# A change to a kernel

A Trainium2 kernel in Tile. Each change is traced through the code before it is run; then its result is given, and at the end why.

## The inputs

From the reference program:

~~~python
D_MODEL = 1024
BATCH = 1
SEQ = 1024
DEPTH = 1
DEC_BATCH = 8
DEC_SEQ = 1
PAST_LEN = 8192
PAGE_SIZE = 128
D_A = D_MODEL
CHUNK = 128
N_GROUPS_A = D_A // CHUNK
GD_A = D_A // N_GROUPS_A
D_B = D_MODEL
POOL_WINDOWS = (2, 4, 8, 16)
N_GROUPS_B = len(POOL_WINDOWS)
GD_B = D_B // N_GROUPS_B
POOL_BUF = max(POOL_WINDOWS) - 1
PLE_DIM = 256
EPS = 1e-6
SPLITS = (D_A, 2 * D_A, 3 * D_A, 3 * D_A + D_B, 3 * D_A + 2 * D_B, 3 * D_A + 2 * D_B + D_MODEL)
D_IN = 3 * D_A + 2 * D_B + 2 * D_MODEL
kernel_name = "gated_chunk_gmlp_pool_hybrid_step"
_drawn_inputs = setup_inputs
def setup_inputs(seed: int = 0) -> dict:
    key = jax.random.key(seed)
    ks = jax.random.split(key, 32)
    f32 = jnp.float32
    nrm = lambda k, shape, s: jax.random.normal(k, shape, f32) * s
    return {
        "x_prompt": nrm(ks[0], (BATCH, SEQ, D_MODEL), 1.0),
        "x_sample": nrm(ks[1], (DEC_BATCH, DEC_SEQ, D_MODEL), 1.0),
        "state_pool": nrm(ks[2], (DEPTH, DEC_BATCH, POOL_BUF, D_B), 1.0),
        "p_prompt": nrm(ks[3], (DEPTH, BATCH, SEQ, PLE_DIM), 1.0),
        "p_sample": nrm(ks[4], (DEPTH, DEC_BATCH, DEC_SEQ, PLE_DIM), 1.0),
        "pre_g": 1.0 + nrm(ks[5], (DEPTH, D_MODEL), 0.02),
        "w_in": nrm(ks[6], (DEPTH, D_MODEL, D_IN), D_MODEL ** -0.5),
        "ln_g": 1.0 + nrm(ks[7], (DEPTH, D_A), 0.02),
        "ln_b": nrm(ks[8], (DEPTH, D_A), 0.02),
        "w_s": nrm(ks[9], (DEPTH, N_GROUPS_A, CHUNK, CHUNK), CHUNK ** -0.5),
        "b_s": 1.0 + nrm(ks[10], (DEPTH, N_GROUPS_A, CHUNK), 0.02),
        "w_pool": nrm(ks[11], (DEPTH, N_GROUPS_B, GD_B, GD_B), GD_B ** -0.5),
        "pool_scale": 1.0 + nrm(ks[12], (DEPTH, D_B), 0.02),
        "w_pa": nrm(ks[13], (DEPTH, D_A, D_MODEL), D_A ** -0.5),
        "w_pb": nrm(ks[14], (DEPTH, D_B, D_MODEL), D_B ** -0.5),
        "w_out": nrm(ks[15], (DEPTH, D_MODEL, D_MODEL), D_MODEL ** -0.5),
        "post_g": 1.0 + nrm(ks[16], (DEPTH, D_MODEL), 0.02),
        "w_ple": nrm(ks[17], (DEPTH, PLE_DIM, D_MODEL), PLE_DIM ** -0.5),
        "w_pg": nrm(ks[18], (DEPTH, D_MODEL, D_MODEL), D_MODEL ** -0.5),
        "ple_in_g": 1.0 + nrm(ks[19], (DEPTH, D_MODEL), 0.02),
        "ple_out_g": 1.0 + nrm(ks[20], (DEPTH, D_MODEL), 0.02),
    }
def setup_inputs(seed=0):
    import zlib
    import numpy as np
    out = dict(_drawn_inputs(seed))
    spreads = {}
    factors = {'ln_g': 8.01,
     'ln_b': 8.462,
     'b_s': 33.898,
     'pool_scale': 23.579,
     'post_g': 13.128,
     'ple_in_g': 29.597,
     'ple_out_g': 19.795}
    for name, (base, spread) in spreads.items():
        noise = np.random.default_rng([zlib.crc32(name.encode()), seed]).standard_normal(out[name].shape)
        drawn = base * np.exp(spread * noise) if base else spread * noise
        out[name] = __import__('jax').numpy.asarray(drawn.astype(out[name].dtype))
    for name, factor in factors.items():
        out[name] = (out[name] * factor).astype(out[name].dtype)
    return out
~~~

## The kernel

This version passes the check below. Lines that stand in the diff are not repeated here, as marked.

~~~python
from contextlib import ExitStack
import concourse.bass as bass
import concourse.tile as tile
from concourse import mybir
from concourse._compat import with_exitstack
from concourse.masks import make_identity
F32 = mybir.dt.float32
F32R = mybir.dt.float32r
BF16 = mybir.dt.bfloat16
AF = mybir.ActivationFunctionType
ALU = mybir.AluOpType
P = 128
D = 1024
NB = D // P
SEQ = 1024
NS = 8
T = SEQ + NS
NJ = 3
JW = T // NJ
HALF = 512
EPS = 1e-6
POOL_BUF = 15
WINDOWS = (2, 4, 8, 16)
PLE = 256
SLOTS = 52
U0, V0, ZA0, XB0, ZB0, GA0, GB0 = (i * D for i in range(7))
@with_exitstack
def tile_hybrid_step(
    ctx: ExitStack,
    tc: tile.TileContext,
    x_prompt, x_sample, state_pool, p_prompt, p_sample, pre_g, w_in, ln_g, ln_b,
    w_s, b_s, w_pool, pool_scale, w_pa, w_pb, w_out, post_g, w_ple, w_pg,
    ple_in_g, ple_out_g,
    y_prompt, y_sample, o_chunk_v, o_pool, o_schunk_v, o_spool,
):
    nc = tc.nc
    cpool = ctx.enter_context(tc.tile_pool(name="consts", bufs=1))
    spool = ctx.enter_context(tc.tile_pool(name="slots", bufs=SLOTS))
    small = ctx.enter_context(tc.tile_pool(name="small", bufs=48))
    psum = ctx.enter_context(tc.tile_pool(name="psum", bufs=8, space=bass.MemoryType.PSUM))
    x_prompt, p_prompt, y_prompt = x_prompt[0], p_prompt[0, 0], y_prompt[0]
    x_sample, p_sample, y_sample = x_sample[:, 0], p_sample[0, :, 0], y_sample[:, 0]
    w_in, w_pa, w_pb, w_out, w_ple, w_pg = w_in[0], w_pa[0], w_pb[0], w_out[0], w_ple[0], w_pg[0]
    w_s, b_s, w_pool, state = w_s[0], b_s[0], w_pool[0], state_pool[0]
    n_name = [0]
    def slot(name, shape=(P, T), dt=F32):
        n_name[0] += 1
        return spool.tile(list(shape), dt, tag="slot", name=f"{name}_{n_name[0]}", bufs=SLOTS,
                          padded_shape=None)
    def sm(name):
        n_name[0] += 1
        return small.tile([P, 1], F32, tag="sm", name=f"{name}_{n_name[0]}")
    def bank(name):
        n_name[0] += 1
        return psum.tile([P, 512], F32, tag="bank", name=f"{name}_{n_name[0]}")
    f32 = lambda ap: ap.bitcast(F32)
    def split(src, hi, lo):
        nc.scalar.activation(out=hi, in_=src, func=AF.Copy)
        nc.vector.tensor_tensor(out=lo, in0=src, in1=f32(hi), op=ALU.subtract)
    def dma(out, in_):
        nc.sync.dma_start(out=out, in_=in_)
    ident = cpool.tile([P, P], F32, tag="ident", name="ident")
    make_identity(nc, ident)
    mhalf = cpool.tile([P, 1], F32, tag="mhalf", name="mhalf")
    nc.gpsimd.memset(mhalf, -0.5)
    rc = cpool.tile([P, POOL_BUF], F32, tag="rc", name="rc")
    for j in range(POOL_BUF):
        nc.gpsimd.memset(rc[:, j : j + 1], 1.0 / (j + 1))
    junk = cpool.tile([P, D], BF16, tag="junk", name="junk")
    def rstd(parts, n=P):
        t = sm("ms")
        if len(parts) == 2:
            s = sm("ss")
            nc.gpsimd.tensor_tensor(out=s[:n], in0=parts[0][:n], in1=parts[1][:n], op=ALU.add)
        else:
            s = parts[0]
        nc.gpsimd.tensor_scalar(out=t[:n], in0=s[:n], scalar1=1.0 / D, scalar2=EPS,
                                op0=ALU.mult, op1=ALU.add)
        r = sm("rstd")
        nc.gpsimd.tensor_tensor(out=r[:n], in0=t[:n], in1=mhalf[:n], op=ALU.pow)
        return r
    def square_sum(src, n=P):
        s = sm("ssq")
        nc.scalar.activation(out=junk[:n, : src.shape[1]], in_=src, func=AF.Square, accum_out=s[:n])
        return s
    class Moving:
# ... lines 87 to 101 stand in the diff
        for k in range(w.nk):
            wh, wl = w.at(n, k)
            nc.tensor.matmul(ps, hi(k), wh, start=k == 0, stop=False)
            nc.tensor.matmul(ps, hi(k), wl, start=False, stop=False)
            nc.tensor.matmul(ps, lo(k), wh, start=False, stop=k == w.nk - 1)
    def sample_matmul(st, w, n):
        ps = bank("sps")
        for k in range(w.nk):
            wh, wl = w.at(n, k)
            nc.tensor.matmul(ps, st[:, k, :], wh, start=k == 0, stop=False)
            nc.tensor.matmul(ps, st[:, k, :], wl, start=False, stop=k == w.nk - 1)
        low = slot("slow", (P, HALF))
        nc.scalar.activation(out=low[:NS, :], in_=ps[32 : 32 + NS, :], func=AF.Copy)
        full = slot("sfull", (P, HALF))
        nc.vector.tensor_tensor(out=full[:NS, :], in0=ps[:NS, :], in1=low[:NS, :], op=ALU.add)
        return full
    def transposed_split(ps, gain, hi, lo):
        if gain is None:
            nc.scalar.activation(out=hi, in_=ps, func=AF.Copy)
            nc.vector.tensor_tensor(out=lo, in0=ps, in1=f32(hi), op=ALU.subtract)
        else:
            nc.scalar.activation(out=hi, in_=ps, func=AF.Copy, scale=gain)
            nc.vector.scalar_tensor_tensor(out=lo, in0=ps, scalar=gain, in1=f32(hi),
                                           op0=ALU.mult, op1=ALU.subtract)
    def transpose_pair(srcs, hi, lo, t0, gains, nk):
        n = len(srcs) * P
        for k2 in range(0, nk, 2):
            ps = bank("pst")
            for kk in range(2):
                for i, s in enumerate(srcs):
                    o = kk * n + i * P
                    nc.tensor.transpose(ps[:, o : o + P], s[:, (k2 + kk) * P : (k2 + kk + 1) * P], ident)
            for kk in range(2):
                k = k2 + kk
                transposed_split(ps[:, kk * n : (kk + 1) * n], gains[k],
                                 hi[k][:, t0 : t0 + n], lo[k][:, t0 : t0 + n])
    def sample_stationary(src, gains, nk):
        st = slot("sst", (P, nk, P), F32R)
        nc.gpsimd.memset(f32(st), 0.0)
        for k4 in range(0, nk, 4):
            m = min(4, nk - k4)
            ps = bank("psst")
            for kk in range(m):
                nc.tensor.transpose(ps[:, kk * P : (kk + 1) * P],
                                    src[:, (k4 + kk) * P : (k4 + kk + 1) * P], ident)
            for kk in range(m):
# ... lines 148 to 207 stand in the diff
        nm = sm("nmean")
        nc.gpsimd.tensor_scalar(out=nm[:n], in0=s[:n], scalar1=-1.0 / D, scalar2=None, op0=ALU.mult)
        ssq = sm("vssq")
        nc.scalar.activation(out=junk[:n], in_=v[:n], func=AF.Square, bias=nm[:n], accum_out=ssq[:n])
        r = rstd([ssq], n)
        nc.vector.tensor_scalar(out=v[:n], in0=v[:n], scalar1=nm[:n], scalar2=r[:n],
# ... lines 214 to 249 stand in the diff
        for n in range(2):
            full = sample_matmul(xst, wv, n)
            s = sm("svs")
            nc.scalar.activation(out=v[:NS, n * HALF : (n + 1) * HALF], in_=full[:NS, :],
                                 func=AF.Gelu_apprx_tanh, accum_out=s[:NS])
# ... lines 255 to 260 stand in the diff
                             start=True, stop=True)
# ... lines 262 to 295 stand in the diff
            self.src, self.nk, self.rhs, self.done = src, nk, rhs, done
    def start_load(u):
        u.raw = slot("wraw", (P, u.nk, P))
        dma(u.raw, u.src.rearrange("(k p) m -> p k m", p=P))
    def start_split(u):
        u.hi = slot("whi", (P, u.nk, P), F32R)
        u.lo = slot("wlo", (P, u.nk, P), F32R)
        split(u.raw, u.hi, u.lo)
    def products(u):
        hi, lo = u.rhs()
        ps = [bank("acc") for _ in range(NJ)]
        for k in range(u.nk):
            for i, (w, x) in enumerate(((u.hi, hi), (u.hi, lo), (u.lo, hi))):
                for j in range(NJ):
                    nc.tensor.matmul(ps[j][:, :JW], w[:, k, :], x[k][:, j * JW : (j + 1) * JW],
                                     start=k == 0 and i == 0, stop=k == u.nk - 1 and i == 2)
        return [p[:, :JW] for p in ps]
    def js(t, j):
        return t[:, j * JW : (j + 1) * JW]
    def activated(ps, func, name):
        t = slot(name)
        for j in range(NJ):
            nc.scalar.activation(out=js(t, j), in_=ps[j], func=func)
        return t
    def mul(out, a, b):
        nc.vector.tensor_tensor(out=out, in0=a, in1=b, op=ALU.mult)
    def split_tile(src, name):
        hi, lo = slot(name + "h", dt=F32R), slot(name + "l", dt=F32R)
        split(src, hi, lo)
        return hi, lo
    x_rhs = lambda: (xh, xl)
    inp = lambda c0, b: w_in[:, c0 + b * P : c0 + (b + 1) * P]
    gates = {}
    ya_h, ya_l = [None] * NB, [None] * NB
    yb_h, yb_l = [None] * NB, [None] * NB
    m1 = [None] * NB
    def do_u(b):
        def done(ps):
            gates["u", b] = activated(ps, AF.Gelu_apprx_tanh, "u")
        return Unit(inp(U0, b), NB, x_rhs, done)
    def do_za(b):
        def done(ps):
            z = activated(ps, AF.Silu, "za")
            g = gates.pop(("u", b))
            mul(g, g, z)
            mul(g, g, smix[b])
            ya_h[b], ya_l[b] = split_tile(g, "ya")
        return Unit(inp(ZA0, b), NB, x_rhs, done)
    def do_gate(c0, b, key):
        def done(ps):
            gates[key, b] = activated(ps, AF.Sigmoid, key)
        return Unit(inp(c0, b), NB, x_rhs, done)
    def do_pa(b):
        def done(ps):
            m1[b] = gates.pop(("ga", b))
            for j in range(NJ):
                mul(js(m1[b], j), ps[j], js(m1[b], j))
# ... lines 353 to 358 stand in the diff
            levels = w.bit_length() - 1
            if b == 0:
                st = slot("state", (P, D))
                dma(st[: NS * POOL_BUF], state.rearrange("b r d -> (b r) d"))
                state_sb["s"] = st
                state_sb["tail"] = slot("tail", (P, D))
            if b % 2 == 0:
                m = small.tile([P, NS], F32, tag="mask", name=f"mask{b}", bufs=2)
                nc.gpsimd.memset(m, 1.0)
                nc.gpsimd.affine_select(out=m, in_=m, pattern=[[-POOL_BUF, NS]], compare_op=ALU.is_ge,
                                        fill=0.0, base=w - 1 - POOL_BUF, channel_multiplier=1)
                nc.gpsimd.affine_select(out=m, in_=m, pattern=[[POOL_BUF, NS]], compare_op=ALU.is_ge,
                                        fill=0.0, base=POOL_BUF - 1, channel_multiplier=-1)
                state_sb["m"] = m
            x = activated(ps, AF.Copy, "xb")
            n = NS * POOL_BUF
# ... lines 375 to 383 stand in the diff
            for lev in range(levels):
                d = 1 << lev
                o = free.pop(0)
                nc.vector.tensor_tensor(out=o[:, d:SEQ], in0=s[:, d:SEQ], in1=s[:, : SEQ - d], op=ALU.add)
                nc.gpsimd.tensor_copy(out=o[:, :d], in_=s[:, :d])
                if s is not x:
                    free.append(s)
                s = o
            nc.vector.tensor_tensor(out=s[:, SEQ:T], in0=sp[:, :NS], in1=x[:, SEQ:T], op=ALU.add)
            fix = small.tile([P, POOL_BUF], F32, tag="fix", name=f"fix{b}", bufs=2)
            nc.vector.tensor_tensor(out=fix[:, : w - 1], in0=s[:, : w - 1], in1=rc[:, : w - 1], op=ALU.mult)
            nc.vector.scalar_tensor_tensor(out=s, in0=s, scalar=1.0 / w, in1=x,
                                           op0=ALU.mult, op1=ALU.subtract)
# ... lines 397 to 406 stand in the diff
            gates["zb", b] = activated(ps, AF.Silu, "zb")
        return Unit(inp(ZB0, b), NB, x_rhs, done)
    def do_mix(b):
        g, half = divmod(b, 2)
# ... lines 411 to 430 stand in the diff
    for b in range(NB):
# ... lines 432 to 568 stand in the diff
_OUTS = [((1, 1024, 1024), 'float32'), ((8, 1, 1024), 'float32'), ((1, 1, 128, 1024), 'float32'),
         ((1, 1, 15, 1024), 'float32'), ((1, 8, 1, 1024), 'float32'), ((1, 8, 15, 1024), 'float32')]
def kernel(**inputs):
    import numpy as _np
    import concourse.bacc as _bacc
    import concourse.tile as _tile
    from concourse import mybir as _mybir
    from concourse.bass_utils import run_bass_kernel_spmd as _run
    nc = _bacc.Bacc("TRN2", target_bir_lowering=False, num_devices=1, dynamic_dma_scratch_size=1024)
    arrays, args = {}, []
    for name in _INS:
        a = _np.ascontiguousarray(inputs[name])
        arrays[f"in_{name}_dram"] = a
        args.append(nc.dram_tensor(f"in_{name}_dram", a.shape, _mybir.dt.from_np(a.dtype), kind="ExternalInput").ap())
# ... lines 583 to 589 stand in the diff
~~~

## The check

Each version is built for the chip and then run in the instruction-level simulator with its race detector on. The run must end, and the outputs must be finite and agree with the reference within bounds. A version can fail by a data race, a semaphore race, a deadlock, NaN or inf, wrong values, a read of memory that it has not written, or a refusal by the build. The simulator fills memory that was never written with NaN and refuses most reads of bytes that still belong to an earlier tile. Tile gives a tile its slot at its first write; tiles of one tag take their slots in the order in which the code first writes them, while other ready work may be reordered; a deadlock over slots is found when the kernel is built.

## Change 1, to the kernel above

~~~diff
--- before.py
+++ after.py
@@ -87,15 +87,20 @@
         def __init__(self, src, nk, name):
             self.src, self.nk, self.name = src, nk, name
             self.raw, self.hi, self.lo = {}, {}, {}
-        def load(self, n):
+        def fetch(self, n):
             for kk in range(self.nk // 2):
-                r = slot(f"{self.name}raw", (P, 2, HALF))
+                r = self.raw[n, kk] = slot(f"{self.name}raw", (P, 2, HALF))
                 dma(r, self.src[kk * 2 * P : (kk + 1) * 2 * P, n * HALF : (n + 1) * HALF]
                     .rearrange("(k p) m -> p k m", p=P))
+        def cut(self, n):
+            for kk in range(self.nk // 2):
                 hi = slot(f"{self.name}hi", (P, 2, HALF), F32R)
                 lo = slot(f"{self.name}lo", (P, 2, HALF), F32R)
-                split(r, hi, lo)
+                split(self.raw.pop((n, kk)), hi, lo)
                 self.hi[n, kk], self.lo[n, kk] = hi, lo
+        def drop(self, n):
+            for kk in range(self.nk // 2):
+                del self.hi[n, kk], self.lo[n, kk]
         def at(self, n, k):
             return self.hi[n, k // 2][:, k % 2, :], self.lo[n, k // 2][:, k % 2, :]
     def token_matmul(ps, hi, lo, w, n):
@@ -148,60 +153,57 @@
                 transposed_split(ps[:, kk * P : kk * P + NS], gains[k4 + kk],
                                  st[:, k4 + kk, :NS], st[:, k4 + kk, 32 : 32 + NS])
         return st
-    def normed(src_dram, n=P):
+    def loaded(src_dram, n=P):
         xt = slot("x", (P, D))
         if n < P:
             nc.gpsimd.memset(xt, 0.0)
         dma(xt[:n], src_dram)
+        return xt
+    def norm(xt, n=P):
         r = rstd([square_sum(xt[:n], n)], n)
         nc.vector.tensor_scalar_mul(xt[:n], xt[:n], r[:n])
-        return xt
+    def x_pair(pair):
+        return [loaded(x_prompt[t * P : (t + 1) * P, :]) for t in (2 * pair, 2 * pair + 1)]
+    xts = {0: x_pair(0)}
     vecs = cpool.tile([P, P], F32, tag="vecs", name="vecs")
     nc.gpsimd.memset(vecs, 0.0)
-    for i, v in enumerate((pre_g, ple_in_g, pool_scale)):
+    for i, v in enumerate((pre_g, pool_scale)):
         dma(vecs[i * NB : (i + 1) * NB, :], v[0].rearrange("(k p) -> k p", p=P))
-    first = [normed(x_prompt[t * P : (t + 1) * P, :]) for t in range(2)]
     wv = Moving(w_in[:, V0 : V0 + D], NB, "wv")
+    wv.fetch(0)
+    xts[1] = x_pair(1)
+    for xt in xts[0]:
+        norm(xt)
     vps = bank("vecs")
     nc.tensor.transpose(vps[:, :P], vecs, ident)
-    gvec = cpool.tile([P, 3 * NB], F32, tag="gvec", name="gvec")
-    nc.vector.tensor_copy(gvec, vps[:, : 3 * NB])
+    gvec = cpool.tile([P, 2 * NB], F32, tag="gvec", name="gvec")
+    nc.vector.tensor_copy(gvec, vps[:, : 2 * NB])
     col = lambda i, k: gvec[:, i * NB + k : i * NB + k + 1]
     pre_cols = [col(0, k) for k in range(NB)]
-    ple_cols = [col(1, k) for k in range(NB)]
     xh = [slot("xh", dt=F32R) for _ in range(NB)]
     xl = [slot("xl", dt=F32R) for _ in range(NB)]
-    transpose_pair(first, xh, xl, 0, pre_cols, NB)
-    wv.load(0)
-    wv.load(1)
-    def spatial_weights():
-        ws = slot("ws", (P, NB, P))
-        dma(ws, w_s.rearrange("h t s -> t h s"))
-        w00 = cpool.tile([P, NB], F32, tag="w00", name="w00")
-        dma(w00, w_s[:, 0, 0].partition_broadcast(P))
+    def x_transposed(pair):
+        transpose_pair(xts.pop(pair), xh, xl, 2 * pair * P, pre_cols, NB)
+    def row_broadcast(src, name):
+        t = slot(name, (P, D))
+        dma(t, src.partition_broadcast(P))
+        return t
+    def spatial_weights(ws, w00):
         diag = cpool.tile([P, NB, NS], F32, tag="diag", name="diag")
         for h in range(NB):
             nc.gpsimd.tensor_scalar(out=diag[:, h, :], in0=ident[:, :NS], scalar1=w00[:, h : h + 1],
                                     scalar2=None, op0=ALU.mult)
         nc.gpsimd.affine_select(out=ws, in_=ws, pattern=[[0, NB], [-1, P]], compare_op=ALU.is_ge,
                                 fill=0.0, base=0, channel_multiplier=1)
-        wh = slot("wsh", (P, NB, P), F32R)
-        wl = slot("wsl", (P, NB, P), F32R)
+        tiles = []
         for h4 in range(0, NB, 4):
+            w = slot("wst", (P, 4, 2, P), F32R)
             ps = bank("psw")
             for i in range(4):
                 nc.tensor.transpose(ps[:, i * P : (i + 1) * P], ws[:, h4 + i, :], ident)
-            split(ps.rearrange("p (h t) -> p h t", t=P), wh[:, h4 : h4 + 4, :], wl[:, h4 : h4 + 4, :])
-        return wh, wl, diag
-    def row_broadcast(src, name):
-        t = slot(name, (P, D))
-        dma(t, src.partition_broadcast(P))
-        return t
-    lng = row_broadcast(ln_g[0], "lng")
-    lnb = row_broadcast(ln_b[0], "lnb")
-    bsb = row_broadcast(b_s.rearrange("h t -> (h t)"), "bsb")
-    smix = None
-    wsh = wsl = diag = None
+            split(ps.rearrange("p (h t) -> p h t", t=P), w[:, :, 0, :], w[:, :, 1, :])
+            tiles.append(w)
+        return tiles, diag
     def layernorm(v, sums, n=P):
         s = sm("vsum")
         nc.gpsimd.tensor_tensor(out=s[:n], in0=sums[0][:n], in1=sums[1][:n], op=ALU.add)
@@ -214,36 +216,40 @@
                                 op0=ALU.add, op1=ALU.mult)
         nc.vector.tensor_tensor(out=v[:n], in0=v[:n], in1=lng[:n], op=ALU.mult)
         nc.vector.tensor_tensor(out=v[:n], in0=v[:n], in1=lnb[:n], op=ALU.add)
-    def v_half(t, n, v, sums):
+    vt, vsums, vhi = {}, {}, {}
+    def v_half(t, n):
+        if n == 0:
+            vt[t], vsums[t] = slot("v", (P, D), F32R), []
         ps = bank("v")
         cols = slice(t * P, (t + 1) * P)
         token_matmul(ps, lambda k: xh[k][:, cols], lambda k: xl[k][:, cols], wv, n)
         s = sm("vs")
-        nc.scalar.activation(out=v[:, n * HALF : (n + 1) * HALF], in_=ps, func=AF.Gelu_apprx_tanh,
-                             accum_out=s)
-        sums.append(s)
-    def v_finish(t, v, sums):
-        layernorm(v, sums)
+        nc.scalar.activation(out=f32(vt[t])[:, n * HALF : (n + 1) * HALF], in_=ps,
+                             func=AF.Gelu_apprx_tanh, accum_out=s)
+        vsums[t].append(s)
+    def v_finish(t):
+        v = f32(vt[t])
+        layernorm(v, vsums[t])
         if t == NB - 1:
             dma(o_chunk_v[0, 0], v)
-        hi = slot("vh", (P, D), F32R)
-        lo = slot("vl", (P, D), F32R)
-        split(v, hi, lo)
-        return hi, lo
-    def spatial(t, hi, lo):
-        for h4 in range(0, NB, 4):
-            ps = bank("mix")
-            for h in range(h4, h4 + 4):
-                o = ps[:, (h - h4) * P : (h - h4 + 1) * P]
-                c = slice(h * P, (h + 1) * P)
-                nc.tensor.matmul(o, hi[:, c], wsh[:, h, :], start=True, stop=False)
-                nc.tensor.matmul(o, hi[:, c], wsl[:, h, :], start=False, stop=False)
-                nc.tensor.matmul(o, lo[:, c], wsh[:, h, :], start=False, stop=True)
-            for h in range(h4, h4 + 4):
-                nc.vector.tensor_tensor(out=smix[h][:, t * P : (t + 1) * P],
-                                        in0=ps[:, (h - h4) * P : (h - h4 + 1) * P],
-                                        in1=bsb[:, h * P : (h + 1) * P], op=ALU.add)
-    def sample_v(xst):
+        vhi[t] = slot("vh", (P, D), F32R)
+        split(v, vhi[t], vt[t])
+    def spatial(pair):
+        for h in range(NB):
+            w = wst[h // 4][:, h % 4]
+            ps = bank("mix").rearrange("p (t c s) -> p t c s", t=2, c=2)
+            c = slice(h * P, (h + 1) * P)
+            for i in range(2):
+                t = 2 * pair + i
+                nc.tensor.matmul(ps[:, i], vhi[t][:, c], w, start=True, stop=False)
+                nc.tensor.matmul(ps[:, i, 0], vt[t][:, c], w[:, 0], start=False, stop=True)
+            o = smix[h][:, 2 * pair * P : (2 * pair + 2) * P].rearrange("p (t s) -> p t s", t=2)
+            nc.vector.tensor_tensor(out=o, in0=ps[:, :, 0], op=ALU.add,
+                                    in1=bsb[:, c].unsqueeze(1).to_broadcast([P, 2, P]))
+            nc.vector.tensor_tensor(out=o, in0=ps[:, :, 1], in1=o, op=ALU.add)
+        for t in (2 * pair, 2 * pair + 1):
+            del vt[t], vhi[t]
+    def sample_v():
         v = slot("sv", (P, D))
         nc.gpsimd.memset(v, 0.0)
         sums = []
@@ -255,6 +261,8 @@
             sums.append(s)
         layernorm(v, sums, NS)
         dma(o_schunk_v[0, :, 0], v[:NS])
+        return v
+    def sample_spatial(v):
         ps = bank("smix")
         for h in range(NB):
             nc.tensor.matmul(ps[:, h * NS : (h + 1) * NS], v[:, h * P : (h + 1) * P], diag[:, h, :],
@@ -262,34 +270,61 @@
         for h in range(NB):
             nc.vector.tensor_scalar(out=smix[h][:, SEQ:T], in0=ps[:, h * NS : (h + 1) * NS],
                                     scalar1=bsb[:, h * P : h * P + 1], scalar2=None, op0=ALU.add)
-    waiting = []
-    sample_x = normed(x_sample, NS)
-    xst = None
-    for pair in range(NB // 2):
-        toks = (2 * pair, 2 * pair + 1)
-        vs = [(slot("v", (P, D)), []) for _ in toks]
-        if pair == 0:
-            nxt = [normed(x_prompt[t * P : (t + 1) * P, :]) for t in (2, 3)]
-        for t, (v, sums) in zip(toks, vs):
-            v_half(t, 0, v, sums)
-        if pair < NB // 2 - 1:
-            transpose_pair(nxt, xh, xl, (2 * pair + 2) * P, pre_cols, NB)
-            if pair < NB // 2 - 2:
-                nxt = [normed(x_prompt[t * P : (t + 1) * P, :]) for t in (2 * pair + 4, 2 * pair + 5)]
-        if pair == 0:
-            wsh, wsl, diag = spatial_weights()
-            smix = [slot("smix") for _ in range(NB)]
-            xst = sample_stationary(sample_x, pre_cols, NB)
-            for k in range(NB):
-                nc.gpsimd.tensor_copy(out=xh[k][:, SEQ:T], in_=f32(xst[:, k, :NS]))
-                nc.gpsimd.tensor_copy(out=xl[k][:, SEQ:T], in_=f32(xst[:, k, 32 : 32 + NS]))
-        for w in waiting:
-            spatial(*w)
-        for t, (v, sums) in zip(toks, vs):
-            v_half(t, 1, v, sums)
-        if pair == 1:
-            sample_v(xst)
-        waiting = [(t, *v_finish(t, v, sums)) for t, (v, sums) in zip(toks, vs)]
+    x_transposed(0)
+    wv.cut(0)
+    wv.fetch(1)
+    for xt in xts[1]:
+        norm(xt)
+    ws = slot("ws", (P, NB, P))
+    dma(ws, w_s.rearrange("h t s -> t h s"))
+    w00 = cpool.tile([P, NB], F32, tag="w00", name="w00")
+    dma(w00, w_s[:, 0, 0].partition_broadcast(P))
+    lng = row_broadcast(ln_g[0], "lng")
+    lnb = row_broadcast(ln_b[0], "lnb")
+    bsb = row_broadcast(b_s.rearrange("h t -> (h t)"), "bsb")
+    xts[2] = x_pair(2)
+    v_half(0, 0)
+    v_half(1, 0)
+    x_transposed(1)
+    wv.cut(1)
+    v_half(2, 0)
+    v_half(3, 0)
+    wst, diag = spatial_weights(ws, w00)
+    v_half(0, 1)
+    v_half(1, 1)
+    for xt in xts[2]:
+        norm(xt)
+    for t in (0, 1):
+        v_finish(t)
+    v_half(2, 1)
+    v_half(3, 1)
+    x_transposed(2)
+    smix = [slot("smix") for _ in range(NB)]
+    spatial(0)
+    for t in (2, 3):
+        v_finish(t)
+    xts[3] = x_pair(3)
+    sample_x = loaded(x_sample, NS)
+    v_half(4, 0)
+    v_half(5, 0)
+    for xt in xts[3]:
+        norm(xt)
+    norm(sample_x, NS)
+    v_half(4, 1)
+    v_half(5, 1)
+    x_transposed(3)
+    xst = sample_stationary(sample_x, pre_cols, NB)
+    for k in range(NB):
+        nc.gpsimd.tensor_copy(out=xh[k][:, SEQ:T], in_=f32(xst[:, k, :NS]))
+        nc.gpsimd.tensor_copy(out=xl[k][:, SEQ:T], in_=f32(xst[:, k, 32 : 32 + NS]))
+    for t in (4, 5):
+        v_finish(t)
+    spatial(1)
+    sv = sample_v()
+    for t in (6, 7):
+        v_half(t, 0)
+    for t in (6, 7):
+        v_half(t, 1)
     units = []
     class Unit:
         def __init__(self, src, nk, rhs, done):
@@ -353,6 +388,15 @@
         return Unit(w_pa[:, b * P : (b + 1) * P], NB, lambda: (ya_h, ya_l), done)
     state_sb = {}
     q_h, q_l = {}, {}
+    later = []
+    def tail_of(b, x):
+        tail = state_sb["tail"]
+        ps = bank("tail")
+        nc.tensor.transpose(ps[:, :P], x[:, T - P : T], ident)
+        nc.scalar.activation(out=tail[96:P, b * P : (b + 1) * P], in_=ps[96:P, :P], func=AF.Copy)
+        if b == NB - 1:
+            dma(o_pool[0, 0], tail[P - NS - POOL_BUF : P - NS, :])
+            dma(o_spool[0, :, POOL_BUF - 1, :], tail[P - NS : P, :])
     def do_xb(b):
         def done(ps):
             w = WINDOWS[b // 2]
@@ -375,9 +419,7 @@
             sp = bank("state")
             nc.tensor.matmul(sp[:, :NS], state_sb["s"][:n, b * P : (b + 1) * P], state_sb["m"][:n, :],
                              start=True, stop=True)
-            nc.tensor.transpose(sp[:, P : 2 * P], x[:, T - P : T], ident)
-            nc.scalar.activation(out=state_sb["tail"][96:P, b * P : (b + 1) * P],
-                                 in_=sp[96:P, P : 2 * P], func=AF.Copy)
+            later.append(lambda: tail_of(b, x))
             s, free = x, [slot("win")]
             if levels > 1:
                 free.append(slot("win"))
@@ -397,10 +439,6 @@
             nc.vector.tensor_tensor(out=s[:, : w - 1], in0=fix[:, : w - 1], in1=x[:, : w - 1],
                                     op=ALU.subtract)
             q_h[b], q_l[b] = split_tile(s, "q")
-            if b == NB - 1:
-                tail = state_sb["tail"]
-                dma(o_pool[0, 0], tail[P - NS - POOL_BUF : P - NS, :])
-                dma(o_spool[0, :, POOL_BUF - 1, :], tail[P - NS : P, :])
         return Unit(inp(XB0, b), NB, x_rhs, done)
     def do_zb(b):
         def done(ps):
@@ -411,20 +449,34 @@
         def done(ps):
             z = gates.pop(("zb", b))
             for j in range(NJ):
-                nc.vector.scalar_tensor_tensor(out=js(z, j), in0=ps[j], scalar=col(2, b), in1=js(z, j),
+                nc.vector.scalar_tensor_tensor(out=js(z, j), in0=ps[j], scalar=col(1, b), in1=js(z, j),
                                                op0=ALU.mult, op1=ALU.mult)
             yb_h[b], yb_l[b] = split_tile(z, "yb")
         return Unit(w_pool[g][:, half * P : (half + 1) * P], 2,
                     lambda: ([q_h[2 * g], q_h[2 * g + 1]], [q_l[2 * g], q_l[2 * g + 1]]), done)
-    m_h, m_l = [None] * NB, [None] * NB
+    m_h, m_l = {}, {}
+    mst = {}
+    def m_split(b):
+        c, k = divmod(b, 4)
+        if not mst:
+            mst["t"] = slot("mst", (P, NB, P), F32R)
+            nc.gpsimd.memset(f32(mst["t"]), 0.0)
+        for q in range(4):
+            if k == 0 or (c, q) not in m_h:
+                m_h[c, q] = slot("mh", (P, 4, 2 * P), F32R)
+                m_l[c, q] = slot("ml", (P, 4, 2 * P), F32R)
+            split(m1[b][:, q * 2 * P : (q + 1) * 2 * P], m_h[c, q][:, k, :], m_l[c, q][:, k, :])
+        st = mst["t"]
+        split(m1[b][:, SEQ:T], st[:, b, :NS], st[:, b, 32 : 32 + NS])
+        m1[b] = None
     def do_pb(b):
         def done(ps):
             g = gates.pop(("gb", b))
             for j in range(NJ):
                 mul(js(g, j), ps[j], js(g, j))
             nc.vector.tensor_tensor(out=m1[b], in0=m1[b], in1=g, op=ALU.add)
-            if b == NB - 1:
-                m_h[b], m_l[b] = split_tile(m1[b], "m")
+            if b >= NB - 2:
+                m_split(b)
         return Unit(w_pb[:, b * P : (b + 1) * P], NB, lambda: (yb_h, yb_l), done)
     for q in range(0, NB, 2):
         units += [do_u(q), do_u(q + 1), do_za(q), do_za(q + 1)]
@@ -432,137 +484,208 @@
         units += [do_gate(GA0, b, "ga"), do_pa(b)]
     for g in range(0, NB, 2):
         units += [do_xb(g), do_xb(g + 1), do_zb(g), do_zb(g + 1), do_mix(g), do_mix(g + 1)]
-    for b in range(NB):
+    for b in range(NB - 2):
         units += [do_gate(GB0, b, "gb"), do_pb(b)]
+    for b in (NB - 2, NB - 1):
+        units.append(do_gate(GB0, b, "gb"))
+    for b in (NB - 2, NB - 1):
+        units.append(do_pb(b))
     wo = Moving(w_out, NB, "wo")
     LOAD, SPLIT = 2, 1
     for i in range(LOAD):
         start_load(units[i])
     for i in range(SPLIT):
         start_split(units[i])
+    for t in (6, 7):
+        v_finish(t)
+    spatial(2)
     for i, u in enumerate(units):
         if i + LOAD < len(units):
             start_load(units[i + LOAD])
         if i + SPLIT < len(units):
             start_split(units[i + SPLIT])
-        if i == 1:
-            for w in waiting:
-                spatial(*w)
+        if i == len(units) - 2:
+            for b in range(NB - 2):
+                m_split(b)
+            wo.fetch(0)
         if i == len(units) - 1:
-            for b in range(NB - 1):
-                m_h[b], m_l[b] = split_tile(m1[b], "m")
-            wo.load(0)
-        u.done(products(u))
+            wo.cut(0)
+        ps = products(u)
+        for f in later:
+            f()
+        later.clear()
+        u.done(ps)
         if i == 0:
             dma(o_spool[0, :, : POOL_BUF - 1, :], state[:, 1:, :])
-    postb = row_broadcast(post_g[0], "postb")
-    wo.load(1)
-    mst = slot("mst", (P, NB, P), F32R)
-    nc.gpsimd.memset(f32(mst), 0.0)
-    for k in range(NB):
-        nc.gpsimd.tensor_copy(out=mst[:, k, :NS], in_=f32(m_h[k][:, SEQ:T]))
-        nc.gpsimd.tensor_copy(out=mst[:, k, 32 : 32 + NS], in_=f32(m_l[k][:, SEQ:T]))
+            later.append(lambda: (spatial(3), sample_spatial(sv)))
     S = NB
-    groups = [(0, 1), (2, 3, S), (4, 5), (6, 7)]
     rows = lambda t: NS if t == S else P
     x_of = lambda t: x_sample if t == S else x_prompt[t * P : (t + 1) * P, :]
     y_of = lambda t: y_sample if t == S else y_prompt[t * P : (t + 1) * P, :]
-    h_of = {}
     wg = Moving(w_pg, NB, "wg")
-    for gi, group in enumerate(groups):
-        xs = {}
-        parts = {t: [] for t in group}
-        for t in group:
-            xs[t] = slot("xres", (P, D))
-            dma(xs[t][: rows(t)], x_of(t))
-            h_of[t] = slot("h", (P, D))
-        for n in range(2):
-            cols = slice(n * HALF, (n + 1) * HALF)
-            for t in group:
-                r = rows(t)
-                if t == S:
-                    ps = sample_matmul(mst, wo, n)
-                else:
-                    ps = bank("o")
-                    tok = slice(t * P, (t + 1) * P)
-                    token_matmul(ps, lambda k: m_h[k][:, tok], lambda k: m_l[k][:, tok], wo, n)
-                parts[t].append(square_sum(ps[:r, :HALF], r))
-                mul(h_of[t][:r, cols], ps[:r, :HALF], postb[:r, cols])
-            if gi == len(groups) - 1:
-                wg.load(n)
-        for t in group:
-            r = rows(t)
-            rs = rstd(parts[t], r)
-            nc.vector.scalar_tensor_tensor(out=h_of[t][:r], in0=h_of[t][:r], scalar=rs[:r],
-                                           in1=xs[t][:r], op0=ALU.mult, op1=ALU.add)
-    ph = [slot("ph", dt=F32R) for _ in range(2)]
-    pl = [slot("pl", dt=F32R) for _ in range(2)]
-    none = [None] * NB
-    for pair in range(NB // 2):
-        src = []
-        for t in (2 * pair, 2 * pair + 1):
-            pt = slot("p", (P, PLE))
-            dma(pt, p_prompt[t * P : (t + 1) * P, :])
-            src.append(pt)
-        transpose_pair(src, ph, pl, 2 * pair * P, none, 2)
-    psl = slot("psamp", (P, PLE))
-    nc.gpsimd.memset(psl, 0.0)
-    dma(psl[:NS], p_sample)
-    pst = sample_stationary(psl, none, 2)
     we = Moving(w_ple, 2, "we")
-    we.load(0)
-    we.load(1)
-    outb = row_broadcast(ple_out_g[0], "outb")
-    def gate_input(t):
+    postb = row_broadcast(post_g[0], "postb")
+    wo.fetch(1)
+    h_of, o_parts = {}, {}
+    def out_half(t, n):
+        r = rows(t)
+        cols = slice(n * HALF, (n + 1) * HALF)
+        if n == 0:
+            h_of[t], o_parts[t] = slot("h", (P, D)), []
+        if t == S:
+            ps = sample_matmul(mst["t"], wo, n)
+        else:
+            ps = bank("o")
+            tok = slice(t % 2 * P, (t % 2 + 1) * P)
+            token_matmul(ps, lambda k: m_h[k // 4, t // 2][:, k % 4, tok],
+                         lambda k: m_l[k // 4, t // 2][:, k % 4, tok], wo, n)
+        o_parts[t].append(square_sum(ps[:r, :HALF], r))
+        mul(h_of[t][:r, cols], ps[:r, :HALF], postb[:r, cols])
+    def out_finish(t):
+        r = rows(t)
+        xs = slot("xres", (P, D))
+        dma(xs[:r], x_of(t))
+        rs = rstd(o_parts[t], r)
+        nc.vector.scalar_tensor_tensor(out=h_of[t][:r], in0=h_of[t][:r], scalar=rs[:r], in1=xs[:r],
+                                       op0=ALU.mult, op1=ALU.add)
+    hn_of, ready = {}, {}
+    def gate_norm(t):
         r = rows(t)
         h = h_of[t]
         rs = rstd([square_sum(h[:r], r)], r)
-        hn = slot("hn", (P, D))
+        hn = hn_of[t] = slot("hn", (P, D))
         if t == S:
             nc.gpsimd.memset(hn, 0.0)
-        nc.vector.tensor_scalar_mul(hn[:r], h[:r], rs[:r])
+        nc.vector.scalar_tensor_tensor(out=hn[:r], in0=h[:r], scalar=rs[:r], in1=pleb[:r],
+                                       op0=ALU.mult, op1=ALU.mult)
+    def gate_input(t):
+        hn = hn_of.pop(t)
         if t == S:
-            return sample_stationary(hn, ple_cols, NB), None
+            ready[t] = sample_stationary(hn, [None] * NB, NB), None
+            return
         hi = slot("hth", (P, NB, P), F32R)
         lo = slot("htl", (P, NB, P), F32R)
         for k4 in range(0, NB, 4):
             ps = bank("pht")
-            for k in range(k4, k4 + 4):
-                nc.tensor.transpose(ps[:, (k - k4) * P : (k - k4 + 1) * P], hn[:, k * P : (k + 1) * P], ident)
-            for k in range(k4, k4 + 4):
-                transposed_split(ps[:, (k - k4) * P : (k - k4 + 1) * P], ple_cols[k], hi[:, k, :], lo[:, k, :])
-        return hi, lo
-    ready = {t: gate_input(t) for t in groups[0]}
-    for gi, group in enumerate(groups):
-        parts = {t: [] for t in group}
-        ge = {t: slot("ge", (P, D)) for t in group}
+            for k in range(4):
+                nc.tensor.transpose(ps[:, k * P : (k + 1) * P], hn[:, (k4 + k) * P : (k4 + k + 1) * P], ident)
+            split(ps.rearrange("p (k t) -> p k t", t=P), hi[:, k4 : k4 + 4], lo[:, k4 : k4 + 4])
+        ready[t] = hi, lo
+    ph, pl = [None] * 2, [None] * 2
+    def embedding_inputs():
+        praw = slot("p", (P, NB, P)), slot("p", (P, NB, P))
+        psl = slot("psamp", (P, PLE))
+        nc.gpsimd.memset(psl, 0.0)
+        for i in range(2):
+            dma(praw[i], p_prompt[:, i * P : (i + 1) * P].rearrange("(t p) c -> p t c", p=P))
+        dma(psl[:NS], p_sample)
+        we.fetch(0)
+        we.fetch(1)
+        for i in range(2):
+            ph[i], pl[i] = slot("ph", dt=F32R), slot("pl", dt=F32R)
+            for t4 in range(0, NB, 4):
+                ps = bank("pp")
+                for t in range(4):
+                    nc.tensor.transpose(ps[:, t * P : (t + 1) * P], praw[i][:, t4 + t, :], ident)
+                c = slice(t4 * P, (t4 + 4) * P)
+                split(ps, ph[i][:, c], pl[i][:, c])
+        st = sample_stationary(psl, [None] * 2, 2)
+        we.cut(0)
+        we.cut(1)
+        return st
+    ge, g_parts = {}, {}
+    def gate_half(t, n):
+        r = rows(t)
+        cols = slice(n * HALF, (n + 1) * HALF)
+        if n == 0:
+            ge[t], g_parts[t] = slot("ge", (P, D)), []
+        hi, lo = ready[t]
+        if t == S:
+            pe = sample_matmul(pst, we, n)
+            pg = sample_matmul(hi, wg, n)
+        else:
+            pg, pe = bank("pg"), bank("pe")
+            tok = slice(t * P, (t + 1) * P)
+            token_matmul(pe, lambda k: ph[k][:, tok], lambda k: pl[k][:, tok], we, n)
+            token_matmul(pg, lambda k: hi[:, k, :], lambda k: lo[:, k, :], wg, n)
+        g = ge[t][:r, cols]
+        nc.scalar.activation(out=g, in_=pg[:r, :HALF], func=AF.Sigmoid)
+        mul(g, pe[:r, :HALF], g)
+        g_parts[t].append(square_sum(g, r))
+        mul(g, g, outb[:r, cols])
+    def gate_finish(t):
+        r = rows(t)
+        rs = rstd(g_parts[t], r)
+        g = ge.pop(t)
         for n in range(2):
             cols = slice(n * HALF, (n + 1) * HALF)
-            for t in group:
-                r = rows(t)
-                hi, lo = ready[t]
-                if t == S:
-                    pg = sample_matmul(hi, wg, n)
-                    pe = sample_matmul(pst, we, n)
-                else:
-                    pg, pe = bank("pg"), bank("pe")
-                    tok = slice(t * P, (t + 1) * P)
-                    token_matmul(pg, lambda k: hi[:, k, :], lambda k: lo[:, k, :], wg, n)
-                    token_matmul(pe, lambda k: ph[k][:, tok], lambda k: pl[k][:, tok], we, n)
-                g = ge[t][:r, cols]
-                nc.scalar.activation(out=g, in_=pg[:r, :HALF], func=AF.Sigmoid)
-                mul(g, pe[:r, :HALF], g)
-                parts[t].append(square_sum(g, r))
-                mul(g, g, outb[:r, cols])
-            if n == 0 and gi + 1 < len(groups):
-                for t in groups[gi + 1]:
-                    ready[t] = gate_input(t)
-        for t in group:
-            r = rows(t)
-            rs = rstd(parts[t], r)
-            nc.vector.scalar_tensor_tensor(out=ge[t][:r], in0=ge[t][:r], scalar=rs[:r],
-                                           in1=h_of[t][:r], op0=ALU.mult, op1=ALU.add)
-            dma(y_of(t), ge[t][:r])
+            nc.vector.scalar_tensor_tensor(out=g[:r, cols], in0=g[:r, cols], scalar=rs[:r],
+                                           in1=h_of[t][:r, cols], op0=ALU.mult, op1=ALU.add)
+            dma(y_of(t)[:, cols], g[:r, cols])
+    for t in range(NB):
+        out_half(t, 0)
+        if t == 1:
+            wo.cut(1)
+    out_half(S, 0)
+    wo.drop(0)
+    wg.fetch(0)
+    pleb = row_broadcast(ple_in_g[0], "pleb")
+    for t in range(2):
+        out_half(t, 1)
+    wg.cut(0)
+    for t in range(2):
+        out_finish(t)
+    for t in range(2):
+        gate_norm(t)
+    for t in (2, 3):
+        out_half(t, 1)
+    for t in range(2):
+        gate_input(t)
+    for t in (4, 5, S):
+        out_half(t, 1)
+    for t in (2, 3):
+        out_finish(t)
+    pst = embedding_inputs()
+    outb = row_broadcast(ple_out_g[0], "outb")
+    for t in (6, 7):
+        out_half(t, 1)
+    for t in (S, 4, 5):
+        out_finish(t)
+    wg.fetch(1)
+    for t in (0, 1):
+        gate_half(t, 0)
+    wg.cut(1)
+    for t in (6, 7):
+        out_finish(t)
+    for t in (2, 3, S):
+        gate_norm(t)
+    for t in (2, 3, S):
+        gate_input(t)
+    for t in (2, 3, S):
+        gate_half(t, 0)
+    for t in (0, 1):
+        gate_half(t, 1)
+        gate_finish(t)
+    for t in (4, 5):
+        gate_norm(t)
+    for t in (4, 5):
+        gate_input(t)
+    for t in (2, 3, S):
+        gate_half(t, 1)
+        gate_finish(t)
+    for t in (6, 7):
+        gate_norm(t)
+    gate_half(4, 0)
+    for t in (6, 7):
+        gate_input(t)
+    gate_half(5, 0)
+    for t in (4, 5):
+        gate_half(t, 1)
+        gate_finish(t)
+    for t in (6, 7):
+        for n in range(2):
+            gate_half(t, n)
+        gate_finish(t)
 _INS = ['x_prompt', 'x_sample', 'state_pool', 'p_prompt', 'p_sample', 'pre_g', 'w_in', 'ln_g', 'ln_b',
         'w_s', 'b_s', 'w_pool', 'pool_scale', 'w_pa', 'w_pb', 'w_out', 'post_g', 'w_ple', 'w_pg',
         'ple_in_g', 'ple_out_g']
@@ -583,7 +706,7 @@
     for i, (shape, dtype) in enumerate(_OUTS):
         dt = _mybir.dt.from_np(_np.dtype(dtype))
         args.append(nc.dram_tensor(f"out_{i}_dram", shape, dt, kind="ExternalOutput").ap())
-    with _tile.TileContext(nc) as tc:
+    with _tile.TileContext(nc, linearize=True) as tc:
         tile_hybrid_step(tc, *args)
     r = _run(nc, [arrays], core_ids=[0])
     return tuple(r.results[0][f"out_{i}_dram"] for i in range(len(_OUTS)))
~~~

### Trace

1. The diff in order:
 - `Moving.load` becomes `fetch` (4 raw slots), `cut` (8 hi/lo slots for nk = 8) and `drop`.
 - `normed` becomes `loaded` plus `norm`. `vecs` and `gvec` hold two vectors, and `ple_in_g` moves to a row tile `pleb`.
 - `spatial_weights` packs hi and lo into two `wst` tiles.
 - v tiles become F32R, with the low part written in place. `spatial` takes a pair and one "mix" bank per h.
 - Phase one is a hand-written order.
 - Units: `later`, `tail_of`, `m_split`, and a changed tail order.
 - Output phases are hand-ordered by `out_half`, `gate_half` and their finish functions.
 - `TileContext(nc, linearize=True)`.

2. `gvec` columns. `enumerate((pre_g, pool_scale))` fills rows 0 to 7 and 8 to 15 of `vecs`. The copy takes `vps[:, : 2 * NB]`, 16 columns. `pre_cols` uses `col(0, k)` and `do_mix` uses `col(1, b)`, which is `pool_scale`. Is a reader of the old column 2 left? `ple_cols` is gone, and `gate_norm` multiplies by `pleb`, which is fetched before the first `gate_norm`. Indices agree.

3. `spatial`, PSUM bits. The bank is viewed as t=2, c=2, s=128, which is 512 fp32. For i=0, `start=True` writes columns 0-255 with hi·wh and hi·wl, then `ps[:, 0, 0]` adds lo·wh. For i=1, `start=True` clears the whole bank's bits. Is a group of i=0 still open then? Its last add is already issued, and the Trainium skill page on PSUM states that only bits are cleared, not data, and that PSUM writes land in issue order. Columns 384-511 get only their start write and need no more. The sum c=0 plus c=1 plus bias is the old three-term product. Each VectorE add has one PSUM input, and `o` is in SBUF. The adds are legal, and the sums equal.

4. v in place. `split(v, vhi[t], vt[t])` reads `v = f32(vt[t])`, writes `vhi[t]` by ScalarE, then VectorE writes the same bytes it reads, element by element and with identical patterns. ScalarE's read of v precedes the overwrite through the dependency on `vhi`. The chunk output for t=7 is read by DMA before the overwrite and is a tracked read. No stale value arises.

5. Space in bytes. A slot is at most 1032·4 = 4128 bytes, and the new shapes (P,4,2,P) and (P,4,2P) are 4096. The pool size is unchanged and `gvec` shrinks. No growth.

6. Slot life in phase one. The tag "slot" has 52 entries, and each tile is live from its first write to its last access.
 - `x_pair(0)` 2, `wv.fetch(0)` 4, `x_pair(1)` 2: 8.
 - `x_transposed(0)` writes xh and xl, 16 tiles, and ends x0 and x1: 22.
 - `wv.cut(0)`: +8, −4 raw: 26. `wv.fetch(1)`: 30.
 - `ws`, `lng`, `lnb`, `bsb`: 34. `x_pair(2)`: 36.
 - `v_half(0, 0)`, `v_half(1, 0)`: 38.
 - `x_transposed(1)` ends two x tiles: 36. `wv.cut(1)`: +8, −4: 40.
 - `v_half(2, 0)`, `v_half(3, 0)`: 42. `spatial_weights`: +2 `wst`, −`ws`: 43.
 - `v_finish` for 0 and 1: +2 `vh`: 45. `x_transposed(2)` ends two: 43.
 - `spatial(0)` first writes all 8 `smix` tiles: 51, then ends v0, v1 and their `vh`: 47.
 - `v_finish` for 2 and 3: 49. `x_pair(3)`: 51. `sample_x`: 52.
 - `v_half(4, 0)` first writes `vt[4]`: 53.

7. Is one of the 52 really dead at `v_half(4, 0)`? The census is as follows.
 - xh/xl: 16, read by every later v matmul and by the units.
 - wv hi/lo: 16. Half 0 is read by `v_half(4..7, 0)` and `sample_v`, half 1 likewise.
 - `smix`: 8, read in `do_za`.
 - `lng`, `lnb`, `bsb`: 3, read by later finishes and by `spatial`.
 - `wst`: 2, read by `spatial(1)` and beyond.
 - v2, v3, vh2, vh3: 4, read by `spatial(1)`.
 - x6, x7: 2, read by `x_transposed(3)`. `sample_x`: 1, read by `sample_stationary`.
 The sum is 16+16+8+3+2+4+3 = 52. Every one has a later reader.

8. Can a slot come free before the write of `vt[4]`? Candidates are x6/x7 through `x_transposed(3)`, `sample_x` through `sample_stationary(sample_x, ...)`, and v2/v3/vh2/vh3 through `spatial(1)`. All stand after `v_half(4, 0)` in the code. Without a fixed order, the scheduler could advance ready work. The old text seems to have needed that kind of motion. Just before its first `smix` writes it holds 16+16+3+2+1 (`xst`) +4 (vh, vl) +2 v +2 x = 46, and the 8 `smix` tiles are still to come.

9. The last hunk adds `linearize=True`. As its name says, instructions keep the written order, so the motion of step 8 is gone. Suppose only each engine keeps its own order: does the write of `vt[4]` still block? That write is the ScalarE Gelu. The `norm` of x6, x7 and `sample_x` begins with `square_sum`, a ScalarE activation placed after it. The transposes of x6/x7 need the normalised values, so neither those tiles nor `sample_x` can be released. `spatial(1)` has its TensorE matmuls behind those same transposes, so v2/v3/vh2/vh3 stay as well. The cycle is closed: slot for `vt[4]` → release of x6 or v2 → work behind `vt[4]`.

10. Unit phase, briefly. `spatial(3)` and `sample_spatial(sv)` run from `later` after unit 1's products, while `do_za` first reads `smix` in the done of unit 2. That order holds. `tail_of` for b=7 runs after the next unit's products, and the columns of `tail` rows 96-127 are all written by then. `tail[P - NS - POOL_BUF : P - NS]` is rows 105-119, inside the written rows.

11. `m_split` near the end. At i = len−2 it handles b=0..5, each `m1[b]` being final. b=6 and 7 split in their own done. `mst` is memset whole, then gets columns `:NS` and `32 : 32 + NS`. `m_h[c, q]` plane k is written for all four k before `out_half`. The sources are sound. `embedding_inputs` and the `we` halves are likewise fetched, cut and then read.

12. Weighing. The arithmetic of the rewrites holds. The deciding place is the 53rd live tile of tag "slot" at `v_half(4, 0)`, with every possible release placed later in a fixed order. It would be found at build, before any value exists. A remaining doubt is how strictly `linearize` binds the order. The forecast is a deadlock over slots.

Verdict before the run: it deadlocks (chance of passing: 17 in 100).

### Result

The version deadlocked.

~~~text
DeadlockException: Deadlock detected!
Tile v_149_716 (needed by I-743, InstActivation from kernel.py::227) is waiting for a slot of tag 'slot' of pool 'slots' (bufs=52); all of that tag's slots are held by bsb_57_227, lnb_56_225, lng_55_223, smix_118_613, smix_119_614, smix_120_615, smix_121_616, smix_122_617, smix_123_618, smix_124_619, smix_125_620, v_78_341, v_81_369, vh_139_690, vh_145_706, wst_84_407, wst_86_415, wvhi_36_181, wvhi_38_185, wvhi_40_189, wvhi_42_193, wvhi_70_325, wvhi_72_329, wvhi_74_333, wvhi_76_337, wvlo_37_182, wvlo_39_186, wvlo_41_190, wvlo_43_194, wvlo_71_326, wvlo_73_330, wvlo_75_334, wvlo_77_338, x_146_70 [cut]
If the tiles on a line above must be live at the same time, raise bufs= for their tag or give some of them another tag.
  line 709, in kernel: with _tile.TileContext(nc, linearize=True) as tc:
~~~

## Why change 1 failed

Another version passed the same check. Against the failing version (the hunks that bear on the fault; 4 others are left out):

~~~diff
--- before.py
+++ after.py
@@ -303,10 +301,11 @@
     spatial(0)
     for t in (2, 3):
         v_finish(t)
+    v_half(4, 0)
+    v_half(5, 0)
+    spatial(1)
     xts[3] = x_pair(3)
     sample_x = loaded(x_sample, NS)
-    v_half(4, 0)
-    v_half(5, 0)
     for xt in xts[3]:
         norm(xt)
     norm(sample_x, NS)
@@ -319,10 +318,10 @@
         nc.gpsimd.tensor_copy(out=xl[k][:, SEQ:T], in_=f32(xst[:, k, 32 : 32 + NS]))
     for t in (4, 5):
         v_finish(t)
-    spatial(1)
-    sv = sample_v()
     for t in (6, 7):
         v_half(t, 0)
+    spatial(2)
+    sample_v(0)
     for t in (6, 7):
         v_half(t, 1)
     units = []
@@ -706,7 +706,7 @@
     for i, (shape, dtype) in enumerate(_OUTS):
         dt = _mybir.dt.from_np(_np.dtype(dtype))
         args.append(nc.dram_tensor(f"out_{i}_dram", shape, dt, kind="ExternalOutput").ap())
-    with _tile.TileContext(nc, linearize=True) as tc:
+    with _tile.TileContext(nc) as tc:
         tile_hybrid_step(tc, *args)
     r = _run(nc, [arrays], core_ids=[0])
     return tuple(r.results[0][f"out_{i}_dram"] for i in range(len(_OUTS)))
~~~

The build stops on slots of tag "slot" under `linearize=True`. Just before `v_half(4, 0)`, 52 tiles are live:
- xh/xl 16
- wv hi/lo 16
- `smix` 8
- `lng`, `lnb`, `bsb` 3
- `wst` 2
- v2, v3 and their `vh` 4
- the two tiles of `x_pair(3)` and `sample_x` 3

The printed holders match. The part cut off in the message likely holds xh, xl and the remaining x tiles. `v_149_716`, needed by I-743, is likely `vt[4]`, written by the Gelu.

Every release stands later in the code. x6 and x7 end in `x_transposed(3)`, `sample_x` in `sample_stationary`, and v2/v3/vh2/vh3 in `spatial(1)`. In written order, the 53rd tile therefore waits for work behind it.

The rule, from the check and the message: tiles live together may not exceed `bufs=52` when no release can move ahead.

The repair puts `v_half(4, 0)`, `v_half(5, 0)` and `spatial(1)` before `x_pair(3)`. The count runs 49, 51, then 47 after `spatial(1)`, then 50 with the x tiles. That cures the shortage at `v_half(4, 0)` in the written order. It also drops `linearize=True`, which gives the scheduler freedom. Either part alone was not run.

On a chip. The build stops while the instructions are being ordered, so no program exists and nothing reaches a chip.

The trace in hindsight. The forecast was right. Step 6 decided it with its running count to 53 at `v_half(4, 0)`. Step 7's census of 52 recounts correctly and agrees with the printed holders. Steps 8 and 9 placed every release behind the Gelu.

Step 9 read the meaning of `linearize` from its name, and its fallback on per-engine order rested on the code. The result confirms a deadlock under that flag. It does not settle whether the same text would build without it. Step 8's count of 46 recounts; its remark that the old text seems to have needed early motion is isolated by no run.

To carry over. When a change hand-orders phases that share one slot tag and also passes `linearize=True`, count live tiles at each first write in code order. Check that some tile's last use stands before the write that exceeds `bufs`.
